# Layer norm statistics in the conformer branch of the token mixer: variance reduction and the ordering around it on ScalarE, VectorE and TensorE

A Trainium2 kernel in raw Bass, reviewed for correctness before it was run.

## The reference

~~~python
import jax, jax.numpy as jnp
from jax import lax
import numpy as np
D_MODEL = 1024
BATCH = 1
SEQ = 256
DEPTH = 2
D_CONF = 512
CONF_KERNEL = 31
D_SHORT = 512
SHORT_KERNEL = 3
D_FF_DENSE = 2816
N_EXPERTS = 8
TOP_K = 2
D_FF_EXPERT = 3584
RMS_EPS = 1e-6
LN_EPS = 1e-5
IN_COLS = 2 * D_CONF + 3 * D_SHORT + 2 * D_MODEL
kernel_name = "hybrid_conformer_shortconv_moe_trunk"
def rmsnorm(x, g):
    xf = x.astype(jnp.float32)
    y = xf * lax.rsqrt(jnp.mean(xf * xf, axis=-1, keepdims=True) + RMS_EPS)
    return (y * g.astype(jnp.float32)).astype(x.dtype)
def layernorm(x, g, b):
    xf = x.astype(jnp.float32)
    mu = jnp.mean(xf, axis=-1, keepdims=True)
    var = jnp.mean(jnp.square(xf - mu), axis=-1, keepdims=True)
    y = (xf - mu) * lax.rsqrt(var + LN_EPS)
    return (y * g.astype(jnp.float32) + b.astype(jnp.float32)).astype(x.dtype)
def causal_dwconv(x, w):
    k, c = w.shape
    return lax.conv_general_dilated(
        x, w[:, None, :].astype(x.dtype), window_strides=(1,), padding=[(k - 1, 0)],
        dimension_numbers=("NWC", "WIO", "NWC"), feature_group_count=c)
def token_mixer(h, w_in, conv_a, conv_a_bias, ln_a_g, ln_a_b, w_a, conv_b, w_b, w_o):
    z = h @ w_in
    splits = np.cumsum([D_CONF, D_CONF, D_SHORT, D_SHORT, D_SHORT, D_MODEL]).tolist()
    a_val, a_gate, s_b, s_c, s_x, g_a, g_b = jnp.split(z, splits, axis=-1)
    a = a_val * jax.nn.sigmoid(a_gate)
    a = causal_dwconv(a, conv_a) + conv_a_bias
    a = jax.nn.silu(layernorm(a, ln_a_g, ln_a_b))
    y_a = a @ w_a
    u = causal_dwconv(s_c * s_x, conv_b)
    y_b = (s_b * u) @ w_b
    merged = jax.nn.sigmoid(g_a) * y_a + jax.nn.sigmoid(g_b) * y_b
    return merged @ w_o
def swiglu(h, w1, w3, w2):
    return (jax.nn.silu(h @ w1) * (h @ w3)) @ w2
def moe_ffn(h, router, we1, we3, we2):
    logits = (h @ router).astype(jnp.float32)
    top_vals, top_idx = lax.top_k(logits, TOP_K)
    top_w = jax.nn.softmax(top_vals, axis=-1)
    combine = jnp.sum(jax.nn.one_hot(top_idx, N_EXPERTS, dtype=jnp.float32) * top_w[..., None], axis=-2)
    combine = combine.astype(h.dtype)
    out = jnp.zeros_like(h)
    for e in range(N_EXPERTS):
        out = out + combine[..., e:e + 1] * swiglu(h, we1[e], we3[e], we2[e])
    return out
def setup_inputs(seed: int = 0) -> dict:
    key = jax.random.key(seed)
    keys = iter(jax.random.split(key, 64))
    nrm = lambda shape, scale: jax.random.normal(next(keys), shape, jnp.float32) * scale
    gain = lambda n: 1.0 + nrm((n,), 0.02)
    inp = {"x": nrm((BATCH, SEQ, D_MODEL), 1.0)}
    for l in range(DEPTH):
        p = f"l{l}_"
        inp[p + "norm1"] = gain(D_MODEL)
        inp[p + "w_in"] = nrm((D_MODEL, IN_COLS), D_MODEL ** -0.5)
        inp[p + "conv_a"] = nrm((CONF_KERNEL, D_CONF), CONF_KERNEL ** -0.5)
        inp[p + "conv_a_bias"] = nrm((D_CONF,), 0.02)
        inp[p + "ln_a_g"] = gain(D_CONF)
        inp[p + "ln_a_b"] = nrm((D_CONF,), 0.02)
        inp[p + "w_a"] = nrm((D_CONF, D_MODEL), D_CONF ** -0.5)
        inp[p + "conv_b"] = nrm((SHORT_KERNEL, D_SHORT), SHORT_KERNEL ** -0.5)
        inp[p + "w_b"] = nrm((D_SHORT, D_MODEL), D_SHORT ** -0.5)
        inp[p + "w_o"] = nrm((D_MODEL, D_MODEL), D_MODEL ** -0.5)
        inp[p + "norm2"] = gain(D_MODEL)
        if l % 2 == 0:
            inp[p + "ffn_w1"] = nrm((D_MODEL, D_FF_DENSE), D_MODEL ** -0.5)
            inp[p + "ffn_w3"] = nrm((D_MODEL, D_FF_DENSE), D_MODEL ** -0.5)
            inp[p + "ffn_w2"] = nrm((D_FF_DENSE, D_MODEL), D_FF_DENSE ** -0.5)
        else:
            inp[p + "router"] = nrm((D_MODEL, N_EXPERTS), D_MODEL ** -0.5)
            inp[p + "moe_w1"] = nrm((N_EXPERTS, D_MODEL, D_FF_EXPERT), D_MODEL ** -0.5)
            inp[p + "moe_w3"] = nrm((N_EXPERTS, D_MODEL, D_FF_EXPERT), D_MODEL ** -0.5)
            inp[p + "moe_w2"] = nrm((N_EXPERTS, D_FF_EXPERT, D_MODEL), D_FF_EXPERT ** -0.5)
    inp["final_norm"] = gain(D_MODEL)
    return inp
def reference(x,
              l0_norm1, l0_w_in, l0_conv_a, l0_conv_a_bias, l0_ln_a_g, l0_ln_a_b, l0_w_a, l0_conv_b, l0_w_b, l0_w_o,
              l0_norm2, l0_ffn_w1, l0_ffn_w3, l0_ffn_w2,
              l1_norm1, l1_w_in, l1_conv_a, l1_conv_a_bias, l1_ln_a_g, l1_ln_a_b, l1_w_a, l1_conv_b, l1_w_b, l1_w_o,
              l1_norm2, l1_router, l1_moe_w1, l1_moe_w3, l1_moe_w2,
              final_norm):
    mixer_params = [
        (l0_w_in, l0_conv_a, l0_conv_a_bias, l0_ln_a_g, l0_ln_a_b, l0_w_a, l0_conv_b, l0_w_b, l0_w_o),
        (l1_w_in, l1_conv_a, l1_conv_a_bias, l1_ln_a_g, l1_ln_a_b, l1_w_a, l1_conv_b, l1_w_b, l1_w_o),
    ]
    norm1 = [l0_norm1, l1_norm1]
    norm2 = [l0_norm2, l1_norm2]
    dense_params = [(l0_ffn_w1, l0_ffn_w3, l0_ffn_w2)]
    moe_params = [(l1_router, l1_moe_w1, l1_moe_w3, l1_moe_w2)]
    for layer in range(DEPTH):
        x = x + token_mixer(rmsnorm(x, norm1[layer]), *mixer_params[layer])
        h = rmsnorm(x, norm2[layer])
        if layer % 2 == 0:
            x = x + swiglu(h, *dense_params[layer // 2])
        else:
            x = x + moe_ffn(h, *moe_params[layer // 2])
    return rmsnorm(x, final_norm)
_drawn_inputs = setup_inputs
def setup_inputs(seed=0):
    import zlib
    import numpy as np
    out = dict(_drawn_inputs(seed))
    spreads = {}
    factors = {'l0_ln_a_g': 4.146,
     'l0_ln_a_b': 10.0,
     'l1_conv_a_bias': 4.214,
     'l1_ln_a_g': 13.762,
     'l1_ln_a_b': 64.0,
     'final_norm': 21.239,
     'l0_norm2': 4.213,
     'l1_norm2': 4.19,
     'l1_norm1': 2.965}
    for name, (base, spread) in spreads.items():
        noise = np.random.default_rng([zlib.crc32(name.encode()), seed]).standard_normal(out[name].shape)
        drawn = base * np.exp(spread * noise) if base else spread * noise
        out[name] = __import__('jax').numpy.asarray(drawn.astype(out[name].dtype))
    for name, factor in factors.items():
        out[name] = (out[name] * factor).astype(out[name].dtype)
    return out
~~~

## The kernel before

This version passed the check below.

Parts that the change does not touch are left out, as marked.

~~~python
from contextlib import ExitStack
import concourse.bass as bass
from concourse import mybir
F32 = mybir.dt.float32
F32R = mybir.dt.float32r
I32 = mybir.dt.int32
ALU = mybir.AluOpType
ACT = mybir.ActivationFunctionType
AX = mybir.AxisListType
P = 128
BANK = 512
UNIT = 2048
RAW_SLOTS = 6
SPLIT_SLOTS = 3
RMS_EPS = 1e-6
LN_EPS = 1e-5
class Unit:
    def __init__(self, fixed, item=0, step=0):
        self.n = item * 42 + step * 6 + fixed
        self.first_round = fixed < SPLIT_SLOTS
        self.first_raw_round = fixed < RAW_SLOTS
        self.raw = fixed % RAW_SLOTS
        self.split = fixed % SPLIT_SLOTS
        self.loads = item * 7 + step + (fixed // RAW_SLOTS + 1)
def trunk(nc, ins, out):
    x_in = ins["x"]
    _, SEQ, D = x_in.shape
    TT = SEQ // P
    KD = D // P
    KA, C = ins["l0_conv_a"].shape
    KB, CS = ins["l0_conv_b"].shape
    NC = C // P
    FD = ins["l0_ffn_w1"].shape[1]
    E, _, FE = ins["l1_moe_w1"].shape
    assert TT == 2 and KD == 8 and NC == 4 and CS == C == BANK and D == 2 * BANK
    MOE_CHUNKS = FE // BANK
    assert MOE_CHUNKS == 7 and FE % BANK == 0
    DENSE_CHUNKS = FD // BANK
# ... lines 39 to 41 left out
    NZ = len(z_cols)
    U_WB = 2 * NZ
    U_WA = U_WB + 2
    U_WO = U_WA + 2
    MIX_UNITS = U_WO + 4
    FFN_UNITS = 6 * DENSE_CHUNKS + 3
    LAYER_UNITS = MIX_UNITS + FFN_UNITS
    MOE0 = LAYER_UNITS + MIX_UNITS
    BIAS, LNG, LNB, CONVB = (KA * NC + NC * j for j in range(4))
    NPAR = CONVB + KB * NC
    GDENSE = TT * (DENSE_CHUNKS + 1)
# ... lines 53 to 77 left out
    with ExitStack() as ctx:
        def sb(name, shape, dt=F32):
            return ctx.enter_context(nc.sbuf_tensor(name, [P] + shape, dt))
        def sem(name):
            return ctx.enter_context(nc.semaphore(name))
# ... lines 83 to 87 left out
        gates = sb("gates", [TT, 2 * D])
        a_tok = sb("a_tok", [TT, BANK])
        v_tok = sb("v_tok", [TT, BANK])
        b_tok = sb("b_tok", [TT, BANK])
        actT_hi = sb("actT_hi", [KD, SEQ], F32R)
        actT_lo = sb("actT_lo", [KD, SEQ], F32R)
        branch_hi = [sb(f"branch_hi{b}", [NC, SEQ], F32R) for b in range(2)]
        branch_lo = [sb(f"branch_lo{b}", [NC, SEQ], F32R) for b in range(2)]
        convin_a = sb("convin_a", [NC, KA - 1 + SEQ])
        convin_b = sb("convin_b", [NC, KB - 1 + SEQ])
        conv_a = sb("conv_a", [NC, SEQ])
        conv_b = sb("conv_b", [NC, SEQ])
        ln_sum = sb("ln_sum", [SEQ])
        ln_sd = sb("ln_sd", [SEQ])
        ln_rstd = sb("ln_rstd", [SEQ])
        params_in = [[sb(f"params_in{l}{j}", [P]) for j in range(2)] for l in range(2)]
        params = [sb(f"params{l}", [NPAR]) for l in range(2)]
        gain = sb("gain", [D])
        ident = sb("ident", [P])
        mean_of = sb("mean_of", [P])
        ones = sb("ones", [P])
        before = sb("before", [P])
# ... lines 110 to 116 left out
        iota_e = sb("iota_e", [E])
        iota_s = sb("iota_s", [SEQ])
        logits = sb("logits", [TT, E])
        pair_gt = sb("pair_gt", [TT, E, E])
# ... lines 121 to 136 left out
        sel = sb("sel", [TT, P])
        selT = sb("selT", [SEQ], F32R)
        silu = gates
        g_tok = a_tok
        gT_hi, gT_lo = branch_hi[0], branch_lo[0]
        y_hi, y_lo = (m[1].rearrange("p c n -> p (c n)") for m in (branch_hi, branch_lo))
        ps = ctx.enter_context(nc.psum_tensor("ps", [P, 8, BANK], F32))
# ... lines 144 to 176 left out
        tap_added = sem("tap_added")
        ub_ready = sem("ub_ready")
        branch_hi_ready = [sem(f"branch_hi_ready{b}") for b in range(2)]
        branch_lo_ready = [sem(f"branch_lo_ready{b}") for b in range(2)]
        ln_sum_ready = sem("ln_sum_ready")
        mean_done = sem("mean_done")
        centred = sem("centred")
        squares_ready = sem("squares_ready")
        var_done = sem("var_done")
        ln_sd_ready = sem("ln_sd_ready")
        normed = sem("normed")
# ... lines 188 to 217 left out
        DVE_TILES = NC // 2
        ACT_TAPS = KA * (NC - DVE_TILES)
        TAP_SLOTS = TT * D // SEQ
        TAPS_PER_UNIT = TAP_SLOTS - 1
        def tap(n):
            return h.rearrange("p t d -> p (t d)")[:, SEQ * (n % TAP_SLOTS):SEQ * (n % TAP_SLOTS + 1)]
        RESIDUALS = 3
        COUNT_BANK = 6
# ... lines 226 to 295 left out
        def _(eng):
# ... lines 297 to 308 left out
            done(eng.affine_select(out=earlier[:, :, :], in_=earlier[:, :, :], compare_op=ALU.is_ge, fill=1.0,
                                   base=0, pattern=[[-1, E], [1, E]], channel_multiplier=0))
            done(eng.iota(iota_e[:, :], [[1, E]], base=0, channel_multiplier=0, allow_small_or_imprecise_dtypes=True))
            done(eng.iota(iota_s[:, :], [[1, SEQ]], base=0, channel_multiplier=0, allow_small_or_imprecise_dtypes=True))
            eng.memset(mean_of[:, :], 1.0 / C).then_inc(consts_ready, 1)
            eng.memset(ones[:, :], 1.0).then_inc(consts_ready, 1)
            eng.memset(ln_eps[:, :], LN_EPS).then_inc(consts_ready, 1)
# ... lines 316 to 336 left out
            for l in range(2):
# ... lines 338 to 342 left out
                for n in range(ACT_TAPS):
                    c = DVE_TILES + n % (NC - DVE_TILES)
                    acc = conv_a[:, c, :]
                    if n < NC - DVE_TILES:
                        eng.wait_ge(tap_ready, ACT_TAPS * l + n + 1)
                        eng.tensor_scalar(acc, tap(n), params[l][:, BIAS + c:BIAS + c + 1], None,
                                          ALU.add).then_inc(tap_added, 1)
                    else:
                        eng.wait_ge(tap_added, ACT_TAPS * l + n + 1 - (NC - DVE_TILES))
                        eng.wait_ge(tap_ready, ACT_TAPS * l + n + 1)
                        eng.tensor_tensor(acc, acc, tap(n), ALU.add).then_inc(tap_added, 1)
                if l == 0:
                    lo(Unit(MIX_UNITS + 1))
                load_gain(eng, 2 * l + 2)
        @block.scalar
        def _(eng):
# ... lines 359 to 393 left out
            def mixer(l):
                U = LAYER_UNITS * l
                made = [0]
                def taps(count):
                    for n in range(made[0], min(made[0] + count, ACT_TAPS)):
# ... lines 399 to 402 left out
                        if n >= TAP_SLOTS:
                            eng.wait_ge(tap_added, ACT_TAPS * l + n + 1 - TAP_SLOTS)
                        nc.scalar.activation(tap(n), convin_a[:, c, k:k + SEQ], ACT.Copy,
                                             scale=params[l][:, k * NC + c:k * NC + c + 1]).then_inc(tap_ready, 1)
                        made[0] = n + 1
                for j in range(3, 6):
                    hi(Unit(U + j))
                from_z(l, A_GATE, ACT.Sigmoid, lambda t: gates[:, t, BANK:2 * BANK], sig_ready,
                       (g_ready, GDENSE) if l else None)
                hi(Unit(U + 6))
                if l == 0:
                    for m in range(2):
                        eng.wait_ge(paramsT_done, m + 1)
                        nc.scalar.activation(params[m][:, :], ps[:, 6 + m, 0:NPAR], ACT.Copy).then_inc(params_ready, 1)
                hi(Unit(U + 7))
                from_z(l, S_C, ACT.Copy, lambda t: gates[:, t, 0:BANK], c_ready)
                for t in range(TT):
                    eng.wait_ge(aT_done, TT * l + t + 1)
                    if t == 0 and l == 0:
                        eng.wait_ge(pads_ready, 2)
                    if t == 0 and l:
                        eng.wait_ge(centred, l)
                    nc.scalar.activation(convin_a[:, :, KA - 1 + P * t:KA - 1 + P * t + P],
                                         ps[:, 6 + t, :].rearrange("p (c n) -> p c n", c=NC),
                                         ACT.Copy).then_inc(convin_a_ready, 1)
                for j in range(8, 12):
                    hi(Unit(U + j))
                    taps(TAPS_PER_UNIT)
                from_z(l, S_B, ACT.Copy, lambda t: b_tok[:, t, :], b_ready)
                for t in range(TT):
                    eng.wait_ge(vT_done, TT * l + t + 1)
                    if t == 0 and l:
                        eng.wait_ge(ub_ready, TT * l)
                    nc.scalar.activation(convin_b[:, :, KB - 1 + P * t:KB - 1 + P * t + P],
                                         ps[:, 6 + t, :].rearrange("p (c n) -> p c n", c=NC),
                                         ACT.Copy).then_inc(convin_b_ready, 1)
                for k in range(G0, NZ - 1):
                    for j in range(2):
                        hi(Unit(U + 2 * k + 2 + j))
                        taps(TAPS_PER_UNIT)
                    at = (k - G0) * BANK
                    from_z(l, k, ACT.Sigmoid, lambda t: gates[:, t, at:at + BANK], gate_ready,
                           (v_ready, TT * (l + 1)) if k == G0 else (a_ready, TT * (l + 1)))
                taps(ACT_TAPS)
                eng.wait_ge(ub_ready, TT * (l + 1))
                nc.scalar.activation(branch_hi[1][:, :, :], conv_b[:, :, :], ACT.Copy).then_inc(branch_hi_ready[1], 1)
                hi(Unit(U + U_WB))
                eng.wait_ge(centred, l + 1)
                nc.scalar.activation(a_tok[:, :, :].rearrange("p t n -> p (t n)"),
                                     conv_a[:, :, :].rearrange("p c n -> p (c n)"),
                                     ACT.Square).then_inc(squares_ready, 1)
                hi(Unit(U + U_WB + 1))
                at3 = 3 * BANK
                from_z(l, NZ - 1, ACT.Sigmoid, lambda t: gates[:, t, at3:at3 + BANK], gate_ready)
                eng.wait_ge(var_done, l + 1)
                eng.wait_ge(consts_ready, 3)
                nc.scalar.activation(ln_sd[:, :], ps[:, 7, 0:SEQ], ACT.Sqrt, bias=ln_eps[:, :]).then_inc(ln_sd_ready, 1)
                hi(Unit(U + U_WA))
                eng.wait_ge(normed, l + 1)
                act = v_tok[:, :, :].rearrange("p t n -> p (t n)")
                for c in range(NC):
                    nc.scalar.activation(act[:, SEQ * c:SEQ * (c + 1)], conv_a[:, c, :], ACT.Silu,
                                         bias=params[l][:, LNB + c:LNB + c + 1],
                                         scale=params[l][:, LNG + c:LNG + c + 1]).then_inc(lnsilu_ready, 1)
                eng.wait_ge(lnsilu_ready, NC * (l + 1))
                nc.scalar.activation(branch_hi[0][:, :, :].rearrange("p c n -> p (c n)"), act,
                                     ACT.Copy).then_inc(branch_hi_ready[0], 1)
                hi(Unit(U + U_WA + 1))
                hi(Unit(U + U_WO))
                transposed_hi(3 * l + 1, 0)
                hi(Unit(U + U_WO + 1))
                hi(Unit(U + U_WO + 2))
                transposed_hi(3 * l + 1, 1)
                hi(Unit(U + U_WO + 3))
            def chunk_silu(done_n, g, nt, width):
                eng.wait_ge(unit_done, done_n)
                if not (isinstance(g, int) and g == 0):
                    eng.wait_ge(g_ready, g)
                for t in range(nt):
                    nc.scalar.activation(silu[:, t, 0:width], ps[:, 4 + t, 0:width], ACT.Silu).then_inc(silu_ready, 1)
            def gT_high(g, nt, width):
                for t in range(nt):
                    eng.wait_ge(gT_done, g + t + 1)
                    k = width // P
                    nc.scalar.activation(gT_hi[:, 0:k, P * t:P * t + P],
                                         ps[:, 4 + t, 0:width].rearrange("p (k n) -> p k n", k=k),
                                         ACT.Copy).then_inc(gT_hi_ready, 1)
            def dense():
                F = MIX_UNITS
                hi(Unit(F + 3))
                chunk_silu(F + 2, 0, TT, BANK)
                for c in range(1, DENSE_CHUNKS):
                    b = F + 6 * c - 2
# ... lines 496 to 549 left out
            def body(i, following):
# ... lines 551 to 556 left out
                eng.wait_ge(selT_done, i + 1)
                nc.scalar.activation(selT[:, :], ps[:, 5, 0:SEQ], ACT.Copy).then_inc(selT_ready, 1)
                with eng.Fori(2, MOE_CHUNKS) as c:
                    chunk(c)
# ... lines 561 to 578 left out
        def _(eng):
# ... lines 580 to 589 left out
            def norm(k, t):
                s = 2 * k + t
                eng.wait_ge(sumsq_ready, s + 1)
                a, y, w = (m[:, s:s + 1] for m in (sumsq, rstd, newton))
                done(nc.vector.tensor_scalar(a, a, RMS_EPS, 0.5, ALU.add, ALU.mult))
                done(nc.vector.tensor_scalar(y.bitcast(I32), a.bitcast(I32), -0.5, float(0x5F3759DF - (1 << 22)),
                                             ALU.mult, ALU.add))
                for n in range(3):
                    done(nc.vector.scalar_tensor_tensor(out=w, in0=y, scalar=a, in1=y, op0=ALU.mult, op1=ALU.mult))
                    if n < 2:
                        done(nc.vector.scalar_tensor_tensor(out=y, in0=w, scalar=-1.5, in1=y, op0=ALU.add, op1=ALU.mult))
                done(nc.vector.tensor_scalar(w, w, -1.0, 1.5, ALU.mult, ALU.add))
                done(nc.vector.tensor_tensor(y, y, w, ALU.mult))
                eng.wait_ge(*((gain_landed, 16 * k) if k else (first_gain_landed, 16)))
                nc.vector.scalar_tensor_tensor(out=h[:, t, :], in0=x[:, t, :], scalar=rstd[:, s:s + 1],
                                               in1=gain[:, :], op0=ALU.mult, op1=ALU.mult).then_inc(h_ready, 1)
            def residual(q, t, end):
# ... lines 607 to 610 left out
                for b in range(2):
                    part = x[:, t, BANK * b:BANK * (b + 1)]
                    nc.vector.tensor_tensor(part, part, ps[:, 2 * t + b, :], ALU.add).then_inc(x_ready, 1)
            def transposed_lo(r, t):
                for b in range(2):
# ... lines 616 to 632 left out
            def mixer(l):
                U = LAYER_UNITS * l
# ... lines 635 to 643 left out
                def conv_taps(n):
                    for _ in range(min(n, len(taps))):
# ... lines 646 to 649 left out
                        if k:
                            eng.wait_ge(conv_a_dve, len(taps_all) * l + len(mine) + 1 - DVE_TILES)
                        src = convin_a[:, c, k:k + SEQ]
                        w = par[:, k * NC + c:k * NC + c + 1]
                        if k == 0:
                            ins_ = nc.vector.tensor_scalar(conv_a[:, c, :], src, w, par[:, BIAS + c:BIAS + c + 1],
                                                           ALU.mult, ALU.add)
                        else:
                            ins_ = nc.vector.scalar_tensor_tensor(out=conv_a[:, c, :], in0=src, scalar=w,
                                                                  in1=conv_a[:, c, :], op0=ALU.mult, op1=ALU.add)
                        ins_.then_inc(conv_a_dve, 1)
                        mine.append((k, c))
                taps_all = list(taps)
                for j in range(3, 6):
                    lo(Unit(U + j))
                product(A_VAL, a_tok, gates[:, :, BANK:2 * BANK], sig_ready, a_ready)
                for j in range(6, 9):
                    lo(Unit(U + j))
                conv_taps(8)
                lo(Unit(U + 9))
                product(S_X, v_tok, gates[:, :, 0:BANK], c_ready, v_ready)
                conv_taps(6)
                for j in range(10, U_WB):
                    lo(Unit(U + j))
                    conv_taps(6 if j < 14 else 10)
                    if j == 14:
                        eng.wait_ge(convin_b_ready, TT * (l + 1))
                        for k in range(KB):
                            for c in range(NC):
                                src = convin_b[:, c, k:k + SEQ]
                                w = par[:, CONVB + k * NC + c:CONVB + k * NC + c + 1]
                                if k == 0:
                                    ins_ = nc.vector.tensor_scalar(conv_b[:, c, :], src, w, None, ALU.mult)
                                else:
                                    eng.wait_ge(conv_b_dve, NC * (KB * l + k - 1) + c + 1)
                                    ins_ = nc.vector.scalar_tensor_tensor(out=conv_b[:, c, :], in0=src, scalar=w,
                                                                          in1=conv_b[:, c, :], op0=ALU.mult, op1=ALU.add)
                                ins_.then_inc(conv_b_dve, 1)
                conv_taps(len(taps))
                eng.wait_ge(conv_a_dve, DVE_TILES * KA * (l + 1))
                eng.wait_ge(tap_added, ACT_TAPS * (l + 1))
                nc.vector.tensor_reduce(ln_sum[:, :], conv_a[:, :, :].rearrange("p c n -> p n c"), AX.X,
                                        ALU.add).then_inc(ln_sum_ready, 1)
                eng.wait_ge(conv_b_dve, NC * KB * (l + 1))
                for t in range(TT):
                    eng.wait_ge(bT_done, TT * l + t + 1)
                    part = conv_b[:, :, P * t:P * t + P]
                    nc.vector.tensor_tensor(part, part, ps[:, 6 + t, :].rearrange("p (c n) -> p c n", c=NC),
                                            ALU.mult).then_inc(ub_ready, 1)
                lo(Unit(U + U_WB))
                eng.wait_ge(mean_done, l + 1)
                nc.vector.tensor_tensor(conv_a[:, :, :], conv_a[:, :, :],
                                        ps[:, 6:7, 0:SEQ].to_broadcast([P, NC, SEQ]),
                                        ALU.subtract).then_inc(centred, 1)
                eng.wait_ge(ub_ready, TT * (l + 1))
                eng.wait_ge(branch_hi_ready[1], l + 1)
                nc.vector.tensor_tensor(branch_lo[1][:, :, :], conv_b[:, :, :], branch_hi[1][:, :, :],
                                        ALU.subtract).then_inc(branch_lo_ready[1], 1)
                lo(Unit(U + U_WB + 1))
                eng.wait_ge(ln_sd_ready, l + 1)
                done(nc.vector.reciprocal(ln_rstd[:, :], ln_sd[:, :]))
                eng.wait_ge(centred, l + 1)
                nc.vector.tensor_tensor(conv_a[:, :, :], conv_a[:, :, :],
                                        ln_rstd[:, :].rearrange("p (a n) -> p a n", a=1).to_broadcast([P, NC, SEQ]),
                                        ALU.mult).then_inc(normed, 1)
                lo(Unit(U + U_WA))
                eng.wait_ge(branch_hi_ready[0], l + 1)
                nc.vector.tensor_tensor(branch_lo[0][:, :, :].rearrange("p c n -> p (c n)"),
                                        v_tok[:, :, :].rearrange("p t n -> p (t n)"),
                                        branch_hi[0][:, :, :].rearrange("p c n -> p (c n)"),
                                        ALU.subtract).then_inc(branch_lo_ready[0], 1)
                lo(Unit(U + U_WA + 1))
                eng.wait_ge(unit_done, U + U_WA)
                eng.wait_ge(gate_ready, 4 * (l + 1))
                for t in range(TT):
                    for b in range(2):
                        done(nc.vector.tensor_tensor(h[:, t, BANK * b:BANK * (b + 1)], ps[:, 2 * t + b, :],
                                                     gates[:, t, D + BANK * b:D + BANK * (b + 1)], ALU.mult))
                for t in range(TT):
                    if t == 0:
                        eng.wait_ge(ya_tile0_done, l + 1)
                    else:
                        eng.wait_ge(unit_done, U + U_WO)
                    for b in range(2):
                        ga = gates[:, t, BANK * b:BANK * (b + 1)]
                        done(nc.vector.tensor_tensor(ga, ps[:, 4 + 2 * t + b, :], ga, ALU.mult))
                    nc.vector.tensor_tensor(h[:, t, :], h[:, t, :], gates[:, t, 0:D], ALU.add).then_inc(merged_ready, 1)
                    if t == 0:
                        lo(Unit(U + U_WO))
                        transposed_lo(3 * l + 1, 0)
                        lo(Unit(U + U_WO + 1))
                lo(Unit(U + U_WO + 2))
                transposed_lo(3 * l + 1, 1)
                lo(Unit(U + U_WO + 3))
            def chunk_g(done_n, g, nt, width):
                eng.wait_ge(unit_done, done_n)
                for t in range(nt):
                    eng.wait_ge(silu_ready, g + t + 1)
                    nc.vector.tensor_tensor(g_tok[:, t, 0:width], ps[:, 6 + t, 0:width], silu[:, t, 0:width],
                                            ALU.mult).then_inc(g_ready, 1)
# ... lines 750 to 756 left out
            def dense():
                F = MIX_UNITS
# ... lines 759 to 776 left out
            def routing():
# ... lines 778 to 780 left out
                for t in range(TT):
                    eng.wait_ge(logits_done, t + 1)
                    parts = ps[:, 4 + t, 0:2 * E]
                    done(v.tensor_copy(logits[:, t, :], parts[:, E:2 * E]))
                    done(v.tensor_tensor(logits[:, t, :], parts[:, 0:E], logits[:, t, :], ALU.add))
                    done(v.tensor_tensor(pair_gt[:, t], other[:, t], one[:, t], ALU.is_gt))
                    done(v.tensor_tensor(pair_eq[:, t], other[:, t], one[:, t], ALU.is_equal))
                    done(v.tensor_tensor(pair_eq[:, t], pair_eq[:, t], earlier[:, :, :], ALU.mult))
                    done(v.tensor_tensor(pair_gt[:, t], pair_gt[:, t], pair_eq[:, t], ALU.add))
                    done(v.tensor_reduce(rank[:, t, :], pair_gt[:, t], AX.X, ALU.add))
                    v.tensor_scalar(chosen[:, t, :], rank[:, t, :], 1.5, None, ALU.is_lt).then_inc(chosen_ready, 1)
                done(v.tensor_reduce(top[:, :], logits[:, :, :], AX.X, ALU.max))
                v.tensor_tensor(logits[:, :, :], logits[:, :, :],
                                top[:, :].rearrange("p (t a) -> p t a", a=1).to_broadcast([P, TT, E]),
# ... lines 795 to 797 left out
                done(v.tensor_tensor(prob[:, :, :], prob[:, :, :], chosen[:, :, :], ALU.mult))
                done(v.tensor_reduce(total[:, :], prob[:, :, :], AX.X, ALU.add))
                done(v.reciprocal(total[:, :], total[:, :]))
                done(v.tensor_tensor(route[:, :, TT:2 * TT].rearrange("p e t -> p t e"), prob[:, :, :],
                                     total[:, :].rearrange("p (t a) -> p t a", a=1).to_broadcast([P, TT, E]), ALU.mult))
                eng.wait_ge(count_done, 1)
                done(v.scalar_tensor_tensor(out=place[:, :, :], in0=ps[:, 0:TT, 0:E],
                                            scalar=1.0, in1=chosen[:, :, :], op0=ALU.add, op1=ALU.mult))
                done(v.tensor_scalar(route[:, :, 0:TT].rearrange("p e t -> p t e"), place[:, :, :], -1.0, None, ALU.add))
            def overflow():
                v = nc.vector
                done(v.tensor_scalar(over[:, :], ps[:, COUNT_BANK, 0:E], float(P) + 0.5, None, ALU.is_gt))
                over_j = over[:, :].rearrange("p (a j) -> p a j", a=1).to_broadcast([P, E, E])
                done(v.tensor_tensor(over_pairs[:, :, :], over_j, earlier[:, :, :], ALU.mult))
                done(v.tensor_reduce(over_before[:, :], over_pairs[:, :, :], AX.X, ALU.add))
                done(v.tensor_tensor(over_index[:, :], over[:, :], iota_e[:, :], ALU.mult))
                done(v.tensor_tensor(over_pairs[:, :, :],
# ... lines 815 to 817 left out
                done(v.tensor_tensor(over_pairs[:, :, :], over_pairs[:, :, :],
                                     over_index[:, :].rearrange("p (a j) -> p a j", a=1).to_broadcast([P, E, E]), ALU.mult))
                done(v.tensor_reduce(items_f[:, 1 + E:1 + 2 * E], over_pairs[:, :, :], AX.X, ALU.add))
                done(v.tensor_copy(items_f[:, 1:1 + E], iota_e[:, :]))
                done(v.tensor_reduce(items_f[:, 0:1], over[:, :], AX.X, ALU.add))
                done(v.tensor_scalar(items_f[:, 0:1], items_f[:, 0:1], float(E), None, ALU.add))
                v.tensor_copy(items[:, :], items_f[:, :]).then_inc(items_ready, 1)
            def select(i, e, group, read_by=None):
# ... lines 826 to 849 left out
            def add_back(i, t):
                eng.wait_ge(cur_ready, i * 2 + 2)
                for b in range(2):
                    eng.wait_ge(scatter_done, i * 4 + 2 * t + b + 1)
                    part = x[:, t, BANK * b:BANK * (b + 1)]
                    nc.vector.scalar_tensor_tensor(out=part, in0=ps[:, scatter_banks[t][b], :],
                                                   scalar=cur_weight[:, t:t + 1], in1=part,
                                                   op0=ALU.mult, op1=ALU.add).then_inc(x_ready, 1)
            def up(i, c, skip=0, last=4):
                units = [moe_unit(kind, i, c, u) for kind in ("w1", "w3") for u in range(2)]
# ... lines 860 to 932 left out
        def _(eng):
            mm = nc.tensor.matmul
            def product(dst, act, w, start, stop):
                (act_hi, act_lo), (wh, wl) = act, w
                mm(dst, act_hi, wh, start=start, stop=False)
                mm(dst, act_hi, wl, start=False, stop=False)
                return mm(dst, act_lo, wh, start=False, stop=stop)
            def weights(u, a, b):
                return w_hi[u.split][:, a:b], w_lo[u.split][:, a:b]
# ... lines 942 to 974 left out
                eng.wait_ge(ready, value)
                for k in range(KD):
                    last = nc.tensor.transpose(ps[:, 4 + 2 * t + k // 4, P * (k % 4):P * (k % 4) + P],
                                               h[:, t, P * k:P * k + P], ident[:, :])
                    if k % 4 == 3:
                        last.then_inc(tT_done, 1)
            def channel_transposes(src, l, ready, done_sem):
                for t in range(TT):
                    eng.wait_ge(ready, TT * l + t + 1)
                    for c in range(NC):
                        last = nc.tensor.transpose(ps[:, 6 + t, P * c:P * c + P], src[:, t, P * c:P * c + P], ident[:, :])
                    last.then_inc(done_sem, 1)
            def mixer(l):
                U = LAYER_UNITS * l
                def z(k):
                    for j in range(2):
                        up_unit(Unit(U + 2 * k + j), j, 2 * (k % 3), TT)
                up_by_tile(U, 3 * l, 0)
                z(A_GATE)
                if l == 0:
                    eng.wait_ge(params_landed, 16 * 10)
                    for m in range(2):
                        a, b = params_in[m]
                        nb = NPAR - KA * NC
                        nc.tensor.transpose(ps[:, 6 + m, 0:KA * NC], a[0:KA * NC, :], ident[0:KA * NC, 0:KA * NC])
                        nc.tensor.transpose(ps[:, 6 + m, KA * NC:NPAR], b[0:nb, :], ident[0:nb, 0:nb]).then_inc(paramsT_done, 1)
                z(S_C)
                if l == 0:
                    eng.wait_ge(params_ready, 2)
                channel_transposes(a_tok, l, a_ready, aT_done)
                z(S_X)
                z(S_B)
                eng.wait_ge(convin_a_ready, TT * (l + 1))
                channel_transposes(v_tok, l, v_ready, vT_done)
                z(G0)
                eng.wait_ge(convin_b_ready, TT * (l + 1))
                channel_transposes(b_tok, l, b_ready, bT_done)
                z(G0 + 1)
                z(G0 + 2)
                eng.wait_ge(gate_ready, 4 * l + 1)
                up_unit(Unit(U + 2 * NZ - 2), 0, 2 * ((NZ - 1) % 3), TT)
                eng.wait_ge(ln_sum_ready, l + 1)
                eng.wait_ge(ub_ready, TT * (l + 1))
                mm(ps[:, 6, 0:SEQ], mean_of[:, :], ln_sum[:, :], start=True, stop=True).then_inc(mean_done, 1)
                up_unit(Unit(U + 2 * NZ - 1), 1, 2 * ((NZ - 1) % 3), TT)
                eng.wait_ge(squares_ready, l + 1)
                for c in range(NC):
                    last = mm(ps[:, 7, 0:SEQ], mean_of[:, :],
                              a_tok[:, :, :].rearrange("p t n -> p (t n)")[:, SEQ * c:SEQ * (c + 1)],
                              start=(c == 0), stop=(c == NC - 1))
                last.then_inc(var_done, 1)
                branch = [(branch_hi[b], branch_lo[b]) for b in range(2)]
                eng.wait_ge(gate_ready, 4 * l + 3)
                eng.wait_ge(branch_lo_ready[1], l + 1)
                for j in range(2):
                    u = Unit(U + U_WB + j)
                    eng.wait_ge(unit_lo, u.n + 1)
                    for q in range(2):
                        for t in range(TT):
                            for b in range(2):
                                last = product(ps[:, 2 * t + b, :], stationary(branch[1], 2 * j + q, t),
                                               weights(u, D * q + BANK * b, D * q + BANK * (b + 1)),
                                               start=(j == 0 and q == 0), stop=(j == 1 and q == 1))
                    last.then_inc(unit_done, 1)
                eng.wait_ge(gate_ready, 4 * l + 4)
                eng.wait_ge(normed, l + 1)
                eng.wait_ge(branch_lo_ready[0], l + 1)
                for t in range(TT):
                    for j in range(2):
                        if t and j:
                            transposes(3 * l + 1, 0, merged_ready, TT * l + 1)
                        last = down_tile(U + U_WA + j, branch[0], 2 * j, t, 4, j == 0, j == 1)
                        if t:
                            last.then_inc(unit_done, 1)
                    if t == 0:
                        last.then_inc(ya_tile0_done, 1)
                for t, j in ((0, 0), (0, 1), (0, 2), (1, 0), (1, 1), (0, 3), (1, 2), (1, 3)):
                    if (t, j) == (0, 2):
                        transposes(3 * l + 1, 1, merged_ready, TT * l + 2)
                    if j in (0, 2):
                        eng.wait_ge(tT_lo, 4 * (3 * l + 1) + 2 * t + j // 2 + 1)
                    last = down_tile(U + U_WO + j, act, 2 * j, t, 0, j == 0, j == 3)
                    if t:
                        last.then_inc(unit_done, 1)
                    elif j == 3:
                        last.then_inc(res_tile0_done, 1)
            def down_tile(n, left, k0, t, bank, first, final):
                u = Unit(n)
                eng.wait_ge(unit_lo, n + 1)
                for q in range(2):
                    for b in range(2):
                        last = product(ps[:, bank + 2 * t + b, :], stationary(left, k0 + q, t),
# ... lines 1067 to 1077 left out
            def dense():
                F = MIX_UNITS
# ... lines 1080 to 1100 left out
                for t in range(TT):
# ... lines 1102 to 1104 left out
                    eng.wait_ge(gT_lo_ready, TT * DENSE_CHUNKS + t + 1)
                    down_tile(b + 4, gT, 0, t, 0, False, True).then_inc(unit_done if t else res_tile0_done, 1)
            def dense_down(n, first, final, count=2):
                for j in range(count):
# ... lines 1109 to 1117 left out
            def routing():
                transposes(5, 0, h_ready, 3 * TT + 1)
                eng.wait_ge(router_ready, 1)
                def count(bank, of, t, first, last):
                    return mm(ps[:, bank, 0:E], of[:, :], chosen[:, t, :], start=first, stop=last)
                for t in range(TT):
                    for k in range(KD):
                        if k % 4 == 0:
                            eng.wait_ge(tT_lo, 4 * 5 + 2 * t + k // 4 + 1)
                        for a, left in enumerate((actT_hi, actT_lo)):
                            last = mm(ps[:, 4 + t, 0:2 * E], left[:, k, P * t:P * t + P],
                                      router_parts[:, k, :, :].rearrange("p a e -> p (a e)"),
                                      start=(k == a == 0), stop=(k == KD - 1 and a == 1))
# ... lines 1131 to 1133 left out
                eng.wait_ge(chosen_ready, 1)
                count(0, before, 0, True, True)
                count(1, ones, 0, True, False)
                count(COUNT_BANK, ones, 0, True, False)
                eng.wait_ge(chosen_ready, 2)
                count(1, before, 1, False, True)
                count(COUNT_BANK, ones, 1, False, True).then_inc(count_done, 1)
            def gather(i, b):
                if b == 0:
                    eng.wait_ge(sel_ready, i * TT + TT)
                for k in range(4 * b, 4 * b + 4):
                    for t in range(TT):
                        last = mm(ps[:, 2 + b, P * (k % 4):P * (k % 4) + P], h[:, t, P * k:P * k + P], sel[:, t, :],
                                  start=(t == 0), stop=(t == TT - 1))
                last.then_inc(gather_done, 1)
# ... lines 1149 to 1171 left out
            def scatter(i):
                eng.wait_ge(selT_ready, i + 1)
                for t in range(TT):
                    for b in range(2):
                        if t == 0:
                            eng.wait_ge(y_lo_ready, i * 2 + b + 1)
                        for y in (y_hi, y_lo):
                            last = mm(ps[:, scatter_banks[t][b], :], selT[:, P * t:P * t + P],
                                      y[:, BANK * b:BANK * (b + 1)], start=y is y_hi, stop=y is y_lo)
                        last.then_inc(scatter_done, 1)
# ... lines 1182 to 1189 left out
            def body(i, following):
# ... lines 1191 to 1195 left out
                last.then_inc(selT_done, 1)
                down(i, 1, True)
                with eng.Fori(2, MOE_CHUNKS) as c:
                    up_w1(i, c)
                    up_w3(i, c)
                    down(i, c, False)
                if following is None:
                    g_transposes(g_of(i, MOE_CHUNKS - 1), 1, BANK, None)
                    down(i, MOE_CHUNKS, False, True)
                    scatter(i)
                else:
# ... lines 1207 to 1209 left out
                    gather(j, 1)
                    down(i, MOE_CHUNKS, False, True)
                    eng.wait_ge(hsel_lo_ready, j * 2 + 2)
                    up_w1(j, 0)
# ... lines 1214 to 1222 left out
def kernel(**inputs):
# ... lines 1224 to 1228 left out
    for name, value in inputs.items():
        a = np.ascontiguousarray(value)
        arrays[f"in_{name}"] = a
        ins[name] = nc.dram_tensor(f"in_{name}", a.shape, mybir.dt.from_np(a.dtype), kind="ExternalInput").ap()
    out = nc.dram_tensor("out", inputs["x"].shape, F32, kind="ExternalOutput").ap()
# ... lines 1234 to 1237 left out
~~~

## The change

The change shortens the layer-norm chain in both mixer layers. The centring subtract and the Square now run before the hi/lo split of weight unit `U_WB`, so the statistics no longer queue behind a weight conversion. VectorE folds the four channel groups of squares into `ln_sum`, so the variance takes one `mean_of` matmul instead of four accumulating ones. The mean matmul also starts once the first `ub` product has released bank 6, and the wait for the second product moves to just before the bank 7 matmul.

~~~diff
--- before.py
+++ after.py
@@ -445,13 +445,13 @@
                            (v_ready, TT * (l + 1)) if k == G0 else (a_ready, TT * (l + 1)))
                 taps(ACT_TAPS)
                 eng.wait_ge(ub_ready, TT * (l + 1))
                 nc.scalar.activation(branch_hi[1][:, :, :], conv_b[:, :, :], ACT.Copy).then_inc(branch_hi_ready[1], 1)
-                hi(Unit(U + U_WB))
                 eng.wait_ge(centred, l + 1)
                 nc.scalar.activation(a_tok[:, :, :].rearrange("p t n -> p (t n)"),
                                      conv_a[:, :, :].rearrange("p c n -> p (c n)"),
                                      ACT.Square).then_inc(squares_ready, 1)
+                hi(Unit(U + U_WB))
                 hi(Unit(U + U_WB + 1))
                 at3 = 3 * BANK
                 from_z(l, NZ - 1, ACT.Sigmoid, lambda t: gates[:, t, at3:at3 + BANK], gate_ready)
                 eng.wait_ge(var_done, l + 1)
@@ -695,17 +695,20 @@
                     eng.wait_ge(bT_done, TT * l + t + 1)
                     part = conv_b[:, :, P * t:P * t + P]
                     nc.vector.tensor_tensor(part, part, ps[:, 6 + t, :].rearrange("p (c n) -> p c n", c=NC),
                                             ALU.mult).then_inc(ub_ready, 1)
-                lo(Unit(U + U_WB))
                 eng.wait_ge(mean_done, l + 1)
                 nc.vector.tensor_tensor(conv_a[:, :, :], conv_a[:, :, :],
                                         ps[:, 6:7, 0:SEQ].to_broadcast([P, NC, SEQ]),
                                         ALU.subtract).then_inc(centred, 1)
                 eng.wait_ge(ub_ready, TT * (l + 1))
                 eng.wait_ge(branch_hi_ready[1], l + 1)
                 nc.vector.tensor_tensor(branch_lo[1][:, :, :], conv_b[:, :, :], branch_hi[1][:, :, :],
                                         ALU.subtract).then_inc(branch_lo_ready[1], 1)
+                eng.wait_ge(squares_ready, l + 1)
+                nc.vector.tensor_reduce(ln_sum[:, :], a_tok[:, :, :].rearrange("p t (c n) -> p n t c", n=SEQ), AX.XY,
+                                        ALU.add).then_inc(ln_sum_ready, 1)
+                lo(Unit(U + U_WB))
                 lo(Unit(U + U_WB + 1))
                 eng.wait_ge(ln_sd_ready, l + 1)
                 done(nc.vector.reciprocal(ln_rstd[:, :], ln_sd[:, :]))
                 eng.wait_ge(centred, l + 1)
@@ -1012,18 +1015,15 @@
                 z(G0 + 1)
                 z(G0 + 2)
                 eng.wait_ge(gate_ready, 4 * l + 1)
                 up_unit(Unit(U + 2 * NZ - 2), 0, 2 * ((NZ - 1) % 3), TT)
-                eng.wait_ge(ln_sum_ready, l + 1)
-                eng.wait_ge(ub_ready, TT * (l + 1))
+                eng.wait_ge(ln_sum_ready, 2 * l + 1)
+                eng.wait_ge(ub_ready, TT * l + 1)
                 mm(ps[:, 6, 0:SEQ], mean_of[:, :], ln_sum[:, :], start=True, stop=True).then_inc(mean_done, 1)
                 up_unit(Unit(U + 2 * NZ - 1), 1, 2 * ((NZ - 1) % 3), TT)
-                eng.wait_ge(squares_ready, l + 1)
-                for c in range(NC):
-                    last = mm(ps[:, 7, 0:SEQ], mean_of[:, :],
-                              a_tok[:, :, :].rearrange("p t n -> p (t n)")[:, SEQ * c:SEQ * (c + 1)],
-                              start=(c == 0), stop=(c == NC - 1))
-                last.then_inc(var_done, 1)
+                eng.wait_ge(ub_ready, TT * (l + 1))
+                eng.wait_ge(ln_sum_ready, 2 * l + 2)
+                mm(ps[:, 7, 0:SEQ], mean_of[:, :], ln_sum[:, :], start=True, stop=True).then_inc(var_done, 1)
                 branch = [(branch_hi[b], branch_lo[b]) for b in range(2)]
                 eng.wait_ge(gate_ready, 4 * l + 3)
                 eng.wait_ge(branch_lo_ready[1], l + 1)
                 for j in range(2):
~~~

## The check

The check is the build for the chip, then a run in the instruction-level simulator with its race detector on. The run must end, and the outputs must be finite and agree with the reference within bounds. The ways it can end:

A. it passes
B. a data race: two accesses to the same memory (SBUF, PSUM or DRAM) that nothing orders, a PSUM bank conflict among them
C. a semaphore race: a wait that different increments can meet, or an increment or clear that is not ordered with a wait and can change what the wait sees
D. deadlock or hang: instructions wait on each other for ever, whether the build finds the cycle, the simulator stops, or the run times out
E. NaN or inf turns up in an output or on the way
F. wrong values: finite, but they differ from the reference by more than the check allows
G. a read of memory that was never written or still holds another tile's data, or an access out of bounds
H. the build refuses the kernel: no space, an operand or instruction that the hardware rules do not allow, or a check of the builder such as low-precision accumulation
I. the chip stops the program with an error

## The review, before the run

**`ln_sum`, now written twice per layer.** This is the riskiest reuse.
- The first reduce raises `ln_sum_ready` to 2l+1, and the mean matmul waits for exactly that.
- VectorE passes `eng.wait_ge(mean_done, l + 1)` before the second reduce. `mean_done` is raised by the matmul that read `ln_sum`, so the overwrite is ordered.
- The second reduce raises the count to 2l+2, which the variance matmul waits for. It cannot arrive early, because it needs `mean_done`.
- Over two layers the increments reach 1, 2, 3, 4 and the waits are 1, 2, 3, 4.
- Layer 1's first reduce follows layer 0's `ln_sd_ready`. ScalarE raises that after `var_done`, so the last PE read is finished.

**`a_tok`.**
- Square overwrites it after ScalarE has waited for `aT_done` on both tiles, so PE's transposes have finished reading.
- The new reader waits `squares_ready, l + 1`.
- The later writers `g_tok` and layer 1's `product` are VectorE instructions behind that read and behind the `ln_sd_ready` chain.

**`conv_a`.**
- The subtract follows `conv_a_dve`, `tap_added` and `mean_done`.
- Square waits `centred`.
- The in-place multiply by `ln_rstd` comes after VectorE has waited for `squares_ready`, so Square has finished reading.

The Trainium skill's VectorE page says program order alone does not make a same-engine read-after-write safe. Each new dependence on VectorE has a semaphore behind it.

**PSUM banks 6 and 7.** This is the weakened wait.
- `bT` tile 0 lies in bank 6 and tile 1 in bank 7.
- The mean matmul writes `ps[:, 6, 0:SEQ]` after `ub_ready` reaches `TT * l + 1`, which is 1 then 3. VectorE has then finished with bank 6.
- VectorE may still be reading bank 7, which is a different bank. The Trainium skill's PSUM page requires ordering per bank and quadrant, and that holds.
- The bank 7 matmul waits `TT * (l + 1)`.
- The two `ub_ready` increments come from one engine in order, so the intermediate count names only tile 0.
- `y_a` tile 1 reuses banks 6 and 7 only after `normed`. By then the centring and the Sqrt have read them.

**Deadlock.** With NZ = 9, `U_WB` is unit 18.
- ScalarE has done `hi` through 17 and VectorE `lo` through 17 before the moved code. PE can therefore finish unit 16, issue the mean matmul and run unit 17 without unit 18.
- ScalarE copies `branch_hi[1]` before it waits for `centred`. VectorE needs `mean_done` for the subtract, then `branch_hi_ready[1]`, then `squares_ready`. No edge points back.
- `hi(18)` and `hi(19)` reuse the split slots of units 15 and 16, both of which PE consumes before the mean matmul.
- PE's wait for 2l+2 needs only Square and the second reduce, both ahead of `hi(18)` and `lo(18)`. `hi` and `lo` stay in ascending order.
- A later `lo(18)` delays the release of its raw slot. Nothing before it needs the unit that reuses that slot.

**Layout and numerics.**
- Square writes flat index 256·channel + token. In `"p t (c n) -> p n t c"` with n = 256, c is 2, the strides are 1, 512 and 256, and the shape is [P, 256, 2, 2].
- `AX.XY` sums the last two dimensions into [P, 256], which covers channel groups 0 to 3 at each token.
- One `mean_of` matmul (1/C) over 128 partitions then gives the mean of 512 squares.
- Everything is fp32. Only the summation order changes.
- The matmul is 256 columns wide with `start=True, stop=True`, the same shape as the mean matmul that already passes.

**Least trusted place.** The two-axis reduce is the only operand form with no precedent in the visible code. It has three free dimensions over an fp32 SBUF tile and writes fp32, and no rule shown forbids it. The early `ub_ready` wait comes next, and the bank numbers close it.

A 91%, B 3%, C 1%, D 2%, E 0.5%, F 1%, G 0.5%, H 1%, I 0%.

Forecast: A

## The result

The version passed the check.

## Which parts matter

Each of these was run through the same check:

- the change without its part at lines 449 to 449 (from `hi(Unit(U + U_WB))`) of the kernel before: failed with a data race ("RaceCondition: Single-core race (core 0) / WRITE(w_hi0) without proper synchronization with prior op WRITE(w_hi0) which is Activation instruction #106, but this WRITE is only synchronized with Activation instructions through #102. / Prior Instruction I-1123 : ACT Activation wait:S[unit_done]>=16 out=[dt.float32r@w_hi0_set:[[2048, 128], [1, 2048]]] in=[dt.float32@raw0_set:[[2048, 128], [1, 2048]], 0, 1, 0] func=ActivationFunctionType.Copy  update:S[unit_hi]++1")
- the change without its part at lines 708 to 708 (from `lo(Unit(U + U_WB + 1))`) of the kernel before: deadlocked ("DeadlockException: Deadlock detected! / simulate(): machine quiescent with 10 timeline(s) still parked — deadlock: /   core 0 I-100: parked on SemWait { wait: SyncWait { sync_type: semaphore, id: 107, ant_name: Some("unit_lo"), wait_mode: sem_ge_imm, wait_value: Some(20), wait_reg: None }, receive_overhead_ns: 0 }")
- the change without its part at lines 1016 to 1025 (from `eng.wait_ge(ln_sum_ready, l + 1)`) of the kernel before: passed the check

## Why

**`ln_sum` carries two different sums per layer.** VectorE writes the channel sum, PE reads it for the mean, then VectorE overwrites it with the sum of squares.
- The overwrite sits behind `eng.wait_ge(mean_done, l + 1)`, and the matmul that read the first sum raises `mean_done`.
- The variance matmul sits behind `eng.wait_ge(ln_sum_ready, 2 * l + 2)`. Increments run 1, 2 in layer 0 and 3, 4 in layer 1, and the PE waits ask for the same numbers.
- A variance wait left at `2 * l + 1` would already be met by the first reduce, so nothing would hold the matmul for the squares (not run).

**The mean matmul is ordered twice.** The run that kept the old PE lines passed, although the extra reduce makes the old wait weak. In layer 1, `l + 1` is 2, a value layer 0's second reduce has already supplied. That run still waits for `ub_ready` at `TT * (l + 1)`. The `ub` products follow the first reduce on VectorE, so their increments cover it. In the shipped version `TT * l + 1` likewise names a product issued after that reduce. So `2 * l + 1` keeps the count honest, but by this reading it is not the only protection.

**Banks 6 and 7.** `eng.wait_ge(ub_ready, TT * l + 1)` asks for tile 0, whose product read `ps[:, 6 + t, :]` at t = 0. PE then writes bank 6 while VectorE may still read bank 7. The variance matmul writes bank 7 after `eng.wait_ge(ub_ready, TT * (l + 1))`. Dropping that second wait would leave the tile 1 read ordered only by the wait for the second reduce, which VectorE issues later (not run).

**The moved splits.** Unit 18 is `U_WB` in layer 0. Its `hi` and `lo` must each run once, and the change moves both.
- With the old `hi` kept beside the new one, the tool reported `WRITE(w_hi0) without proper synchronization` against a prior write that waits `unit_done` at 16. That fits unit 18 converted twice into split slot 0.
- With the block before `lo(Unit(U + U_WB + 1))` left out, both the second reduce and `lo(Unit(U + U_WB))` are gone, and the program deadlocked.

In that run PE, after unit 17, waits for `ln_sum_ready` at 2. ScalarE, further on, waits for `var_done`, which PE would raise after that wait. VectorE, after `lo` of unit 19, waits for `ln_sd_ready`, which ScalarE raises after `var_done`. The next `ln_sum_ready` increment is layer 1's first reduce, later in VectorE's code than that wait. The printed waiter wants `unit_lo` at 20. Units 0 to 17 and 19 give at most 19 before VectorE stops.

In the shipped order nothing points back. The copy to `branch_hi[1]` precedes ScalarE's wait for `centred`. Square precedes `hi` of unit 18, and the second reduce precedes `lo` of unit 18.

**Values.** Square stores flat index 256·channel group + token. The view `"p t (c n) -> p n t c"` with n = 256 puts all four groups in the last two axes, and `AX.XY` sums them. One product with `mean_of` (1/512) finishes the mean. The shipped pass tests this reduce. The run with the old PE lines does not, because there its result has no reader.

The runs do not settle whether the earlier start on bank 6 ever overlaps the tile 1 product, nor which instruction `I-100` is.

## On a chip

The new overlap is a PE write to bank 6 beside a VectorE read of bank 7; the Trainium skill's page "PSUM — Partial Sum Buffer" reports pairs on different banks as clean on trn2, so the bank numbers should hold there. The two-axis fp32 reduce has been built and simulated only, and nothing shown runs it on a chip.

## The review in hindsight

The forecast of a pass was right. The deciding step was counting `ln_sum_ready` as 1, 2, 3, 4 against waits of the same values and pairing that with `mean_done` before the overwrite.

The deadlock section was borne out too. It said that PE's wait for 2l+2 needs only Square and the second reduce, and the run without that reduce, which also lost `lo(Unit(U + U_WB))`, deadlocked. No run tried `hi` and `lo` in another order, so its remark on ascending order stands only on the pass; the second `hi` that raced was a repeat, not a reordering.

One thing was left unsaid, though the step itself was right. The review rested the mean matmul's read of `ln_sum` on `ln_sum_ready` alone. It did not note that the `ub` products follow the first reduce on VectorE, so the `ub_ready` wait covers it as well. The run with the old PE waits passed with a `ln_sum_ready` wait already met in layer 1, which is best explained by that second cover.

The two-axis reduce was fairly named as the place of least trust, and the pass closed it for the simulator.

## What to carry to other kernels

When a buffer gets a second write per trip, recount its semaphore over every trip, and find the signal from the old reader that stands before the overwrite. When a conversion step is moved, check that it runs exactly once: here a kept copy gave a race on the split slot, and a block that lost it together with a reduce gave a deadlock. A wait whose value an earlier trip already supplied may still pass, as here, when another wait names a later instruction of the same in-order compute engine, so look for that cover before calling it a race, and correct the count all the same. Do not carry this cover over to DMAs unchecked: a later DMA's semaphore says nothing about an earlier one's data on SDMA engines that post no increment for the later one, even on the same queue.
